# A change to a kernel

A Trainium2 kernel in Tile. Each change is traced through the code before it is run; then its result is given, and at the end why.

## The inputs

From the reference program:

~~~python
D_MODEL = 1024
BATCH = 1
SEQ = 512
DEPTH = 1
DEC_BATCH = 1
DEC_SEQ = 1024
PAST_LEN = 128
D_MIX = D_MODEL
D_ATTN = D_MIX // 2
D_POOL = D_MIX - D_ATTN
HEAD_DIM = 64
N_HEADS = D_ATTN // HEAD_DIM
N_KV_HEADS = 2
GROUP = N_HEADS // N_KV_HEADS
D_Q = N_HEADS * HEAD_DIM
D_KV = N_KV_HEADS * HEAD_DIM
POOL_WINDOWS = (2, 4, 8, 16)
N_POOL_GROUPS = len(POOL_WINDOWS)
POOL_GROUP_DIM = D_POOL // N_POOL_GROUPS
D_IN = D_Q + 2 * D_KV + D_POOL
D_FF = 4 * D_MODEL
GRID_W = 64
ROPE_THETA = 10000.0
Q_BLOCK = 128
EPS = 1e-6
N_MOD = 6
kernel_name = "hymba_attn_pool_encoder"
_first_inputs = setup_inputs
_drawn_inputs = setup_inputs
def setup_inputs(seed: int = 0) -> dict:
    key = jax.random.key(seed)
    ks = jax.random.split(key, 20)
    f32 = jnp.float32
    def nrm(k, shape, scale):
        return jax.random.normal(k, shape, f32) * scale
    def gain(k, shape):
        return 1.0 + 0.02 * jax.random.normal(k, shape, f32)
    return {
        "x_prompt": nrm(ks[0], (BATCH, SEQ, D_MODEL), 1.0),
        "x_sample": nrm(ks[1], (DEC_BATCH, DEC_SEQ, D_MODEL), 1.0),
        "c_prompt": nrm(ks[2], (BATCH, D_MODEL), 1.0),
        "c_sample": nrm(ks[3], (DEC_BATCH, D_MODEL), 1.0),
        "w_ada": nrm(ks[4], (DEPTH, D_MODEL, N_MOD * D_MODEL), 0.5 * D_MODEL ** -0.5),
        "b_ada": nrm(ks[5], (DEPTH, N_MOD * D_MODEL), 0.01),
        "g_pre_mix": gain(ks[6], (DEPTH, D_MODEL)),
        "g_post_mix": gain(ks[7], (DEPTH, D_MODEL)),
        "g_pre_mlp": gain(ks[8], (DEPTH, D_MODEL)),
        "g_post_mlp": gain(ks[9], (DEPTH, D_MODEL)),
        "w_in": nrm(ks[10], (DEPTH, D_MODEL, D_IN), D_MODEL ** -0.5),
        "g_q": gain(ks[11], (DEPTH, HEAD_DIM)),
        "g_k": gain(ks[12], (DEPTH, HEAD_DIM)),
        "w_pool": nrm(ks[13], (DEPTH, N_POOL_GROUPS, POOL_GROUP_DIM, POOL_GROUP_DIM), POOL_GROUP_DIM ** -0.5),
        "pool_scale": gain(ks[14], (DEPTH, D_POOL)),
        "w_out": nrm(ks[15], (DEPTH, D_MIX, D_MODEL), D_MIX ** -0.5),
        "w_ff1": nrm(ks[16], (DEPTH, D_MODEL, D_FF), D_MODEL ** -0.5),
        "w_ff2": nrm(ks[17], (DEPTH, D_FF, D_MODEL), D_FF ** -0.5),
    }
def setup_inputs(seed=0):
    import zlib
    import numpy as np
    out = dict(_first_inputs(seed))
    spreads = {}
    factors = {'b_ada': 3.901,
     'g_pre_mix': 8.0,
     'g_post_mix': 23.143,
     'g_pre_mlp': 98.729,
     'g_post_mlp': 105.773,
     'g_q': 118.64,
     'g_k': 121.396,
     'pool_scale': 68.161}
    for name, (base, spread) in spreads.items():
        noise = np.random.default_rng([zlib.crc32(name.encode()), seed]).standard_normal(out[name].shape)
        drawn = base * np.exp(spread * noise) if base else spread * noise
        out[name] = __import__('jax').numpy.asarray(drawn.astype(out[name].dtype))
    for name, factor in factors.items():
        out[name] = (out[name] * factor).astype(out[name].dtype)
    return out
def setup_inputs(seed=0):
    import zlib
    import numpy as np
    out = dict(_drawn_inputs(seed))
    spreads = {}
    factors = {'g_pre_mlp': 2.675, 'g_post_mlp': 2.771, 'g_q': 8.0, 'g_k': 8.0}
    for name, (base, spread) in spreads.items():
        noise = np.random.default_rng([zlib.crc32(name.encode()), seed]).standard_normal(out[name].shape)
        drawn = base * np.exp(spread * noise) if base else spread * noise
        out[name] = __import__('jax').numpy.asarray(drawn.astype(out[name].dtype))
    for name, factor in factors.items():
        out[name] = (out[name] * factor).astype(out[name].dtype)
    return out
~~~

## The kernel

This version passes the check below. Parts that the changes do not touch are left out, as marked.

~~~python
from contextlib import ExitStack
import concourse.bass as bass
import concourse.tile as tile
from concourse import mybir
from concourse._compat import with_exitstack
F32 = mybir.dt.float32
F32R = mybir.dt.float32r
I32 = mybir.dt.int32
BF16 = mybir.dt.bfloat16
AF = mybir.ActivationFunctionType
AL = mybir.AluOpType
AX = mybir.AxisListType
PSUM = bass.MemoryType.PSUM
KB = 8
NFB = 32
# ... lines 16 to 19 left out
def weave(fg, bgs):
    credit = [0.0] * len(bgs)
    for _ in fg:
        for i, (bg, rate) in enumerate(bgs):
            credit[i] += rate
            while credit[i] >= 1.0:
                credit[i] -= 1.0
                next(bg, None)
def drain(g):
    for _ in g:
        pass
def chain(*gs):
    for g in gs:
        yield from g
@with_exitstack
def hymba_encoder_layer(ctx, tc, xp, xs, ns_, vec, gqk, rope, edge, ident_in, w_ada_c,
                        w_in_k, w_in, w_pool, w_out, w_ff1, w_ff2, yp, ys):
    nc = tc.nc
    T = {0: 512, 1: 1024}
    NH = {0: 1, 1: 2}
    X = {0: xp, 1: xs}
    Y = {0: yp, 1: ys}
    def open_pool(name, bufs=1, **kw):
        g = tc.tile_pool(name=name, bufs=bufs, reuse_waits="tile", **kw)
        p = g.__enter__()
        return p, (lambda: g.__exit__(None, None, None))
    def open_each(prefix, n, **kw):
        ps = [open_pool(f"{prefix}{i}", **kw) for i in range(n)]
        def close():
            for _, c in reversed(ps):
                c()
        return [p for p, _ in ps], close
    const = ctx.enter_context(tc.tile_pool(name="const", bufs=1))
    rpool = ctx.enter_context(tc.tile_pool(name="rpool", bufs=2))
# ... lines 54 to 67 stand in the diff
    vt = const.tile([128, NV], F32, name="vt")
    dma(vt, vec)
    ident = const.tile([128, 128], F32, name="ident")
    dma(ident, ident_in)
    ones = const.tile([128, 128], F32, name="ones")
    nc.vector.memset(ones, 1.0)
    mod = const.tile([128, 48, 2], F32, name="mod")
    a_mix = const.tile([128, KB, 2], F32, name="a_mix")
    a_mlp = const.tile([128, KB, 2], F32, name="a_mlp")
    gg_mix = const.tile([128, KB, 2], F32, name="gg_mix")
    gg_mlp = const.tile([128, KB, 2], F32, name="gg_mlp")
    edge_t = const.tile([128, 4, 2, 8], F32, name="edge_t")
    wp = const.tile([128, 4, 128], F32, name="wp")
    def bvec(off, n):
        return vt[:, off:off + n].unsqueeze(2).to_broadcast([128, n, 2])
    sc = const.tile([128, 2, KB], F32, name="sc")
    cvt = vt[:, V_C:V_C + 16].rearrange("p (c k) -> p c k", c=2)
    nc.scalar.activation(out=sc, in_=cvt, func=AF.Exp, scale=-1.0)
    nc.vector.tensor_scalar(sc, sc, 1.0, None, op0=AL.add)
    nc.vector.reciprocal(sc, sc)
    nc.vector.tensor_tensor(sc, sc, cvt, AL.mult)
    def load_raw(src, n=1024):
        r = rpool.tile([128, 1024], F32, tag="raw", name="raw")
        dma(r[:, :n], src)
        return r
    wp_ = [None]
    def load_w(src, n=1024, dst=None):
        r = load_raw(src, n)
        if dst is None:
            fh, fl = (wp_[0].tile([128, 1024], F32R, tag=t, name=t)[:, :n] for t in ("wh", "wl"))
        else:
            fh, fl = dst()
        nc.scalar.activation(out=fh, in_=r[:, :n], func=AF.Copy)
        nc.vector.tensor_tensor(fl, r[:, :n], fh.bitcast(F32), AL.subtract)
        return tuple(f.rearrange("p (k m) -> p k m", m=128) for f in (fh, fl))
    w_seq = []
    w_ready = []
    AHEAD = 2
    def next_w():
        while w_seq and len(w_ready) < AHEAD + 1:
            w_ready.append(load_w(*w_seq.pop(0)))
        return w_ready.pop(0)
    def mm_tile():
        return ps_mm.tile([128, 512], F32, tag="mm", name="mm")
    def block(ps, wh, wl, acts, ks=range(KB)):
        for i, k in enumerate(ks):
            ah, al = acts[k]
            nc.tensor.matmul(ps, lhsT=wh[:, k, :], rhs=ah, start=(i == 0), stop=False)
            nc.tensor.matmul(ps, lhsT=wh[:, k, :], rhs=al, start=False, stop=False)
            nc.tensor.matmul(ps, lhsT=wl[:, k, :], rhs=ah, start=False, stop=(i == len(ks) - 1))
            if i % 2 or i == len(ks) - 1:
                yield
    def rsqrt_small(out, ms, shape, pool, tag):
        t = pool.tile(shape, F32, tag=tag + "t", name="rs_t")
        nc.vector.tensor_scalar(out.bitcast(I32), ms.bitcast(I32), -0.5, MAGIC, op0=AL.mult, op1=AL.add)
        for _ in range(3):
            nc.vector.tensor_tensor(t, out, out, AL.mult)
            nc.vector.scalar_tensor_tensor(t, t, -0.5, ms, op0=AL.mult, op1=AL.mult)
            nc.vector.scalar_tensor_tensor(out, t, 1.5, out, op0=AL.add, op1=AL.mult)
    def norm_bc(ms, n=4):
        rs = st_p.tile([128, n], F32, tag="nv_rs", name="nv_rs")
        rsqrt_small(rs, ms, [128, n], st_p, "nv")
# ... lines 130 to 133 left out
        rt = st_p.tile([128, n * 128], F32, tag="nv_R", name="nv_R")
        nc.scalar.activation(out=rt, in_=r, func=AF.Copy)
        return rt
    def square_sums(m, sq, first, last):
        n = m.shape[1]
        for j in range(n):
            nc.tensor.matmul(m[:, j, :], lhsT=sq[:, j * 128:(j + 1) * 128], rhs=ones,
                             start=first and j == 0, stop=last and j == n - 1)
    def sums_tile(n=4):
        return ps_m.tile([128, n, 128], F32, tag="m", name="nv_m")
    def norm_sums(m):
        n = m.shape[1]
        ms = st_p.tile([128, n], F32, tag="nv_ms", name="nv_ms")
        nc.vector.tensor_scalar(ms, m[:, :, 0], 1.0 / 1024.0, EPS, op0=AL.mult, op1=AL.add)
        return norm_bc(ms, n)
    def norm_vec(sqs):
        m = sums_tile(sqs[0].shape[1] // 128)
        for i, sq in enumerate(sqs):
            square_sums(m, sq, i == 0, i == len(sqs) - 1)
        return norm_sums(m)
    def sumsq_add(ss, src, m, eng):
        sq = ss if m == 0 else st_p.tile([128, 512], F32, tag="sq", name="sq")[:, :src.shape[-1]]
        nc.scalar.activation(out=sq, in_=src, func=AF.Square)
        if 0 < m < KB - 1:
            eng.tensor_tensor(ss, ss, sq, AL.add)
        return sq
    def modulate(xt, R, a, sh, hh, hl, pin=False, eng=None):
        (eng or nc.vector).tensor_tensor(xt, xt, R, AL.mult)
        ins = nc.scalar.activation(out=xt, in_=xt, func=AF.Identity, bias=sh, scale=a)
        if pin:
            tc.keep_in_program_order(ins)
        nc.scalar.activation(out=hh, in_=xt, func=AF.Copy)
        nc.vector.tensor_tensor(hl, xt, hh.bitcast(F32), AL.subtract)
    def gemv_part(c, jb, r, cb, out):
        return nc.vector.tensor_tensor_reduce(out=out, in0=r, in1=cb, op0=AL.mult, op1=AL.add,
                                              scale=1.0, scalar=0.0, accum_out=mod[:, jb, c:c + 1])
    def mod_mix(c, k):
        mc = mod[:, k:k + 9:8, c]
        nc.vector.tensor_tensor(mc, mc, vt[:, V_B + k:V_B + k + 9:8], AL.add)
        nc.vector.scalar_tensor_tensor(a_mix[:, k, c:c + 1], mod[:, 8 + k, c:c + 1], 1.0,
                                       vt[:, V_GPM + k:V_GPM + k + 1], op0=AL.add, op1=AL.mult)
    def gemv_done(c, j0):
        mc = mod[:, j0:j0 + 8, c]
        nc.vector.tensor_tensor(mc, mc, vt[:, V_B + j0:V_B + j0 + 8], AL.add)
# ... lines 178 to 184 left out
    def gemv_cols(c, cb, lo=16, hi=48, pool=None):
        late = []
# ... lines 187 to 204 left out
        for hf in range(2):
# ... lines 206 to 215 left out
    pq, pq_close = open_pool("pq", side="right")
    pd, pd_close = open_pool("pd", side="right")
    pc, pc_close = open_each("pc", 3, side="right")
    pa, pa_close = open_pool("pa")
# ... lines 220 to 259 left out
    def raw_tile():
        return rpool.tile([128, 1024], F32, tag="raw", name="raw")
    def make_h(c, hf, pool):
        R = R_t[c, hf]
# ... lines 264 to 273 left out
        for k in range(KB):
            if hf == 0:
                mod_mix(c, k)
            hh = pool[k].tile([128, 512], F32R, name=f"hh{hf}_{k}")
            hl = pool[k].tile([128, 512], F32R, name=f"hl{hf}_{k}")
# ... lines 279 to 281 left out
            modulate(x2[:, k % 2], R, a_mix[:, k, c:c + 1], mod[:, k, c:c + 1], hh, hl,
                     eng=nc.gpsimd if hf and k > 3 else nc.vector)
            h_t[c, hf, k] = (hh, hl)
            yield
    def evac(ps, t=None):
        t = st_p.tile([128, 512], F32, tag="ss", name="xT") if t is None else t
# ... lines 288 to 294 left out
    def qk_post(c, hf, xT, blk):
# ... lines 296 to 299 left out
        sq = st_p.tile([128, 512], F32, tag="sq", name="sqh")
# ... lines 301 to 313 left out
        t2 = tmp("t2", "t2")
# ... lines 315 to 321 left out
        hl = inp.tile([128, 2, 512], F32R, tag="rh", name="rh", bufs=2)
        nc.scalar.activation(out=hl[:, 0], in_=tt, func=AF.Copy)
        nc.vector.tensor_tensor(hl[:, 1], tt, hl[:, 0].bitcast(F32), AL.subtract)
        sl = slice(hf * 512, (hf + 1) * 512)
# ... lines 326 to 348 left out
    def u_load(g, f, u):
        lo, hi = (8, 528) if f == 0 else (0, 520)
# ... lines 351 to 384 left out
            po = st_p.tile([128, 512], F32, tag="sq", name="po")
# ... lines 386 to 389 left out
    def in_proj_p():
# ... lines 391 to 396 left out
        ss = st_p.tile([128, 512], F32, tag="ss", name="ss")
# ... lines 398 to 401 left out
        for k in range(KB):
            if k == 0:
                nc.scalar.activation(out=ss, in_=hp[k], func=AF.Square)
            else:
                sq = st_p.tile([128, 512], F32, tag="sq", name="sq")
                nc.scalar.activation(out=sq, in_=hp[k], func=AF.Square)
                nc.vector.tensor_tensor(ss, ss, sq, AL.add)
        R = norm_vec([ss])
        late = []
# ... lines 411 to 415 left out
        for k in range(KB):
            g = []
            for jb in (k, 8 + k):
# ... lines 419 to 421 left out
                ins = gemv_part(0, jb, r, cb0, junk)
# ... lines 423 to 451 left out
        for g in range(1, 4):
            w = pc[3 - g].tile([128, 8, 128], F32, name=f"pu{g}")
            dma(w, w_in[6 + g].rearrange("p k m -> p (k m)"))
            ps = mm_tile()
# ... lines 456 to 466 left out
    def in_proj_s():
        pend = []
        ws = {}
        for blk, hf in [(b, f) for f in range(2) for b in S_IN[:3]] + [(b, f) for b in S_IN[3:] for f in range(2)]:
            if hf == 0:
                ws[blk] = next_w()
            wh, wl = ws[blk]
            ps = mm_tile()
# ... lines 475 to 488 left out
    def attention(c, pool):
# ... lines 490 to 494 left out
        def qk(u, h):
# ... lines 496 to 524 left out
            else:
                nc.vector.tensor_scalar(pr, pr, den, None, op0=AL.mult)
            state[u][h] = pr
        def tr(u, h, f):
            pr = state[u][h]
            t = ps_t.tile([128, 4, 128], F32, tag="t", name="pT")
            for k in range(4):
                nc.tensor.transpose(t[:, k, :], pr[:, (4 * f + k) * 128:(4 * f + k + 1) * 128], ident)
            hi = state[u]["ph"][:, 4 * f:4 * f + 4, h, :]
            lo = state[u]["pl"][:, 4 * f:4 * f + 4, h, :]
            nc.scalar.activation(out=hi, in_=t, func=AF.Copy)
            nc.vector.tensor_tensor(lo, t, hi.bitcast(F32), AL.subtract)
        def pv(u):
            qb, j = units[u]
            kv = j // 2
            st = state.pop(u)
            x = ps_x.tile([128, 2, 128], F32, tag="x", name="x")
            for k in range(nkb):
# ... lines 543 to 545 left out
                if k % 4 == 3:
                    yield
            ao = pool.tile([128, 2, 128], F32, tag="ao", name="ao", bufs=2)
            nc.scalar.activation(out=ao, in_=x, func=AF.Copy)
            put(a_d[c][j].rearrange("h p d t -> (p d) h t")[:, :, qb * 128:(qb + 1) * 128], ao)
        nu = len(units)
        for i in range(2 * nu + 3):
            if i < 2 * nu:
                qk(i // 2, i % 2)
                yield
            if 1 <= i <= 2 * nu:
                for f in range(ns):
                    tr((i - 1) // 2, (i - 1) % 2, f)
                    yield
            if i >= 3 and i % 2 == 1:
                yield from pv((i - 3) // 2)
    ss_t = {}
    acc = {}
    hb = {}
    ring = [[], 0]
    land_ = [None, 0]
    def land():
        return land_[0].tile([128, 512], F32, tag="x", name="x", bufs=land_[1])
    def pair():
        pools, n = ring
        ring[1] += 1
        n %= sum(b for _, b in pools)
        for i, (pool, b) in enumerate(pools):
            if n < b:
                return tuple(pool.tile([128, 512], F32R, tag=f"f{t}{i}", name=f"f{t}", bufs=b) for t in "hl")
            n -= b
    def hi_lo(c, hf):
        return [(t[:, 0], t[:, 1]) for t in hb[c, hf]]
    def out_proj(c, hf):
        sl = slice(hf * 512, (hf + 1) * 512)
        acts = {}
        for k in (4, 5, 6, 7, 0, 1, 2, 3):
            if k < 4:
                if k < 2:
                    r, r2 = acc[c, hf][2 * k:2 * k + 2]
                else:
                    t = raw_tile()
                    r, r2 = t[:, 0:512], t[:, 512:1024]
                for p, z in enumerate((r, r2)):
                    for h in range(2):
                        dma(z[h * 64:h * 64 + 64], a_d[c][k, h, p, :, sl])
                nc.gpsimd.tensor_tensor(r, r, r2, AL.add)
            else:
                r = acc[c, hf][k]
                dma(r, p_d[c][k - 4, :, sl])
            hh, hl = pair()
            nc.scalar.activation(out=hh, in_=r, func=AF.Copy)
            nc.vector.tensor_tensor(hl, r, hh.bitcast(F32), AL.subtract)
            acts[k] = (hh, hl)
        yield
        ss = st_p.tile([128, 512], F32, tag="ss", name="ss")
        for m in range(KB):
            wh, wl = next_w()
            ps = mm_tile()
            yield from block(ps, wh, wl, acts, ks=(4, 5, 6, 7, 0, 1, 2, 3))
            nc.scalar.activation(out=acc[c, hf][m], in_=ps, func=AF.Copy)
            sq = sumsq_add(ss, acc[c, hf][m], m, nc.gpsimd)
        ss_t[c, hf] = ss, sq
    def out_post(c, hf):
        sl = slice(hf * 512, (hf + 1) * 512)
        R = norm_vec(ss_t[c, hf])
        yield
        sqs = []
        if c == 0:
            sums = sums_tile()
        else:
            ss = st_p.tile([128, 512], F32, tag="ss", name="ss2")
        for m in range(KB):
            mx = acc[c, hf][m]
            xt = land()
            dma(xt, X[c][m, :, sl])
            nc.vector.scalar_tensor_tensor(mx, mx, gg_mix[:, m, c:c + 1], R, op0=AL.mult, op1=AL.mult)
            (nc.gpsimd if c == 0 and m in (3, 5, 7) else nc.vector).tensor_tensor(mx, mx, xt, AL.add)
            put(x1_d[c][m, :, sl], mx)
            if c == 0:
                nc.scalar.activation(out=xt, in_=mx, func=AF.Square)
                sqs.append(xt)
                if m > 1:
                    square_sums(sums, sqs[m - 2], m == 2, False)
            else:
                sq = sumsq_add(ss, mx, m, nc.gpsimd)
            yield
        if c == 0:
            for m in (KB - 2, KB - 1):
                square_sums(sums, sqs[m], False, m == KB - 1)
            R2 = norm_sums(sums)
# ... lines 637 to 712 stand in the diff
        steps = range(0, KB, g)
        xts = {}
        def load(m):
            xts[m] = land()
            dma(xts[m].rearrange("p (m t) -> p m t", m=g), x1_d[c][m:m + g, :, sl].rearrange("m p t -> p m t"))
        for m in steps[:lands]:
            load(m)
        R = norm_vec(sqs)
        yield
        for m in steps:
            if m not in xts:
                load(m)
            for i in range(g):
                a = acc[c, hf][m + i][:, t0:t0 + n]
                xt = xts[m][:, i * n:i * n + n]
                out = a if g == 1 else xt
                gg = gg_mlp[:, m + i, c:c + 1]
                if (m + i) % (2 if g == 1 else 3) == 1:
                    nc.scalar.activation(out=a, in_=a, func=AF.Copy, scale=gg)
                    nc.gpsimd.tensor_tensor(a, a, R, AL.mult)
                    nc.gpsimd.tensor_tensor(out, a, xt, AL.add)
                else:
                    nc.vector.scalar_tensor_tensor(a, a, gg, R, op0=AL.mult, op1=AL.mult)
                    nc.vector.tensor_tensor(out, a, xt, AL.add)
                yield
                yield
            dma(Y[c][m:m + g, :, sl].rearrange("m p t -> p m t"),
                (a if g == 1 else xts[m]).rearrange("p (m t) -> p m t", m=g))
    posts = []
    rest = []
    def run_posts():
        while posts:
            for _ in posts.pop(0):
                yield
    cb1 = pa.tile([128, 1024], F32, name="cb1")
    ip = in_proj_p()
    for _ in range(20):
        next(ip)
    setup_rest()
    weave(ip, [(chain(pre_norm(0), pre_norm(1)), 0.32)])
    for z in (pb_close, pa_close, pc_close, pd_close):
        z()
    wpool = ctx.enter_context(tc.tile_pool(name="wpool", bufs=3, reuse_waits="tile"))
    wp_[0] = wpool
    hs, hs_close = open_each("hs", 2 * KB)
# ... lines 758 to 768 stand in the diff
            yield
    weave(chain(first_w(1), make_h(1, 0, hs0), first_w(2)), [(rest[0], 0.5)])
    drain(rest[0])
    pq_close()
    drain(make_h(1, 1, hs1))
    att0, att0_close = open_pool("att0", side="right")
    bg = attention(0, att0)
    gv = gemv_cols(0, cb0, 16, 40, inp)
    gv = chain([0] * 5, gv)
    bg = chain([0] * 6, bg)
    weave(in_proj_s(), [(bg, 1.2), (gv, 0.28)])
    drain(bg)
    drain(gv)
    att0_close()
    attp_close()
    inp_close()
    hs_close()
# ... lines 786 to 795 stand in the diff
    land_[:] = f0, 4
    att1, att1_close = open_pool("att1", side="right")
    bg = attention(1, att1)
    cb = f0.tile([128, 1056], F32, name="cb")
    weave(out_proj(0, 0), [(bg, 0.5)])
    def gemv_rest():
        make_cb(0, cb[:, 0:1024])
        yield from gemv_cols(0, cb[:, 0:1024], 40)
        make_cb(1, cb[:, 0:1024])
        yield from gemv_cols(1, cb[:, 0:1024])
        for g in range(4):
            yield from u_post(1, g, (cb[:, 0:528], cb[:, 528:1056]))
# ... lines 808 to 848 stand in the diff
def _layout(i):
    import numpy as np
    def a(name):
        return np.asarray(i[name])
    def cols(v):
        return v.reshape(-1, 128).T
    def xt(v):
        return v[0].T.reshape(8, 128, -1)
    def stat(w):
        k, m = w.shape
        return w.reshape(k // 128, 128, m // 128, 128).transpose(2, 1, 0, 3)
    w_ada = a("w_ada")[0]
    w_in = a("w_in")[0]
    rows = (np.arange(1024) // 64).astype(np.float32)
    colp = (np.arange(1024) % 64).astype(np.float32)
    inv = (np.float32(1.0) / (np.float32(10000.0) ** (np.arange(16, dtype=np.float32) / np.float32(16)))).astype(np.float32)
    ang = np.concatenate([rows[:, None] * inv, colp[:, None] * inv], axis=1).astype(np.float32)
# ... lines 866 to 873 left out
    out = {
        "xp": xt(a("x_prompt")), "xs": xt(a("x_sample")),
        "ns_": a("x_sample")[0].reshape(8, 128, 1024),
        "vec": np.concatenate([cols(a(n)[0]) for n in ("g_pre_mix", "g_post_mix", "g_pre_mlp", "g_post_mlp",
                                                       "pool_scale", "b_ada", )]
                              + [cols(a("c_prompt")[0]), cols(a("c_sample")[0])], axis=1),
# ... lines 880 to 885 left out
        "w_out": stat(a("w_out")[0]), "w_ff1": stat(a("w_ff1")[0]), "w_ff2": stat(a("w_ff2")[0]),
    }
    return {k: np.ascontiguousarray(v) for k, v in out.items()}
def kernel(**inputs):
    import numpy as np
    import concourse.bacc as bacc
    from concourse.bass_utils import run_bass_kernel_spmd
# ... lines 893 to 895 left out
    for n in _ORDER:
        feed[f"in_{n}"] = arrs[n]
        args.append(nc.dram_tensor(f"in_{n}", arrs[n].shape, mybir.dt.from_np(arrs[n].dtype), kind="ExternalInput").ap())
    for n, t in (("yp", 512), ("ys", 1024)):
        args.append(nc.dram_tensor(f"out_{n}", (8, 128, t), F32, kind="ExternalOutput").ap())
# ... lines 901 to 904 left out
    return tuple(np.ascontiguousarray(res[f"out_{n}"].reshape(1024, t).T[None])
                 for n, t in (("yp", 512), ("ys", 1024)))
~~~

## The check

Each version is built for the chip and then run in the instruction-level simulator with its race detector on. The run must end, and the outputs must be finite and agree with the reference within bounds. A version can fail by a data race, a semaphore race, a deadlock, NaN or inf, wrong values, a read of memory that it has not written, or a refusal by the build. The simulator fills memory that was never written with NaN and refuses most reads of bytes that still belong to an earlier tile. Tile gives a tile its slot at its first write; tiles of one tag take their slots in the order in which the code first writes them, while other ready work may be reordered; a deadlock over slots is found when the kernel is built.

## Change 1, to the kernel above

~~~diff
--- before.py
+++ after.py
@@ -54,14 +54,17 @@
     st_p = ctx.enter_context(tc.tile_pool(name="stats", bufs=2))
     dram = ctx.enter_context(tc.tile_pool(name="dram", bufs=1, space=bass.MemoryType.DRAM))
     ps_mm = ctx.enter_context(tc.tile_pool(name="ps_mm", bufs=2, space=PSUM))
-    ps_s = ctx.enter_context(tc.tile_pool(name="ps_s", bufs=1, space=PSUM))
-    ps_t = ctx.enter_context(tc.tile_pool(name="ps_t", bufs=2, space=PSUM))
-    ps_x = ctx.enter_context(tc.tile_pool(name="ps_x", bufs=1, space=PSUM))
     ps_m = ctx.enter_context(tc.tile_pool(name="ps_m", bufs=1, space=PSUM))
+    ps_s, ps_s_close = open_pool("ps_s", space=PSUM)
+    ps_t, ps_t_close = open_pool("ps_t", bufs=2, space=PSUM)
+    ps_x, ps_x_close = open_pool("ps_x", space=PSUM)
     q_d = {c: dram.tile([4, 64, 2, 2, T[c]], F32, name=f"q_d{c}") for c in (0, 1)}
     a_d = {c: dram.tile([4, 2, 2, 64, T[c]], F32, name=f"a_d{c}") for c in (0, 1)}
     p_d = {c: dram.tile([4, 128, T[c]], F32, name=f"p_d{c}") for c in (0, 1)}
     u_d = dram.tile([4, 128, 1024], F32, name="u_d")
+    f_d = dram.tile([7, 14, 128, 512], F32, name="f_d")
+    fl_d = dram.tile([2, 4, 128, 512], F32, name="fl_d")
+    s1_d = dram.tile([16, 128, 512], F32, name="s1_d")
     x1_d = {c: dram.tile([8, 128, T[c]], F32, name=f"x1_d{c}") for c in (0, 1)}
     dma = nc.sync.dma_start
     put = nc.scalar.dma_start
@@ -637,76 +640,381 @@
         else:
             R2 = norm_vec([ss, sq])
         yield
+        if c == 1 and hf == 1:
+            yield from combine_h(R2)
+            return
         for m, (hh, hl) in enumerate(hi_lo(c, hf)):
-            modulate(acc[c, hf][m], R2, a_mlp[:, m, c:c + 1], mod[:, 24 + m, c:c + 1], hh, hl, pin=c == 1 and hf == 1)
-            yield
-    def ffn_ops(c, groups, split):
-        allh = [(hf, 0, 512) for hf in range(NH[c])]
+            modulate(acc[c, hf][m], R2, a_mlp[:, m, c:c + 1], mod[:, 24 + m, c:c + 1], hh, hl)
+            yield
+    def ffn_ops(groups):
         ops = []
         g0 = done = 0
-        def ff1(fb, hfs):
-            ops.append(((w_ff1[fb],), fb, None, hfs))
         for gi, G in enumerate(groups):
             first, last = gi == 0, gi == len(groups) - 1
-            if first and split:
-                for h in allh:
-                    for fb in range(G):
-                        ff1(fb, [h])
-                done = G
             while done < min(g0 + G + 1, NFB):
-                ff1(done, allh)
+                ops.append(((w_ff1[done],), done, None))
                 done += 1
-            if last and split:
-                for h in allh[:-1] + [(NH[c] - 1, 0, 256), (NH[c] - 1, 256, 256)]:
-                    for m in range(KB):
-                        w = None
-                        if h[0] == 0:
-                            w = (w_ff2[m, :, g0:g0 + G, :], G * 128) + \
-                                ((lambda m=m: tuple(hb[c, 0][m][:, i, :G * 128] for i in range(2)),) if m > 2 else ())
-                        ops.append((w, None, (m, g0, G, first, last), [h]))
-            else:
-                for m in range(KB):
-                    ops.append(((w_ff2[m, :, g0:g0 + G, :], G * 128), None, (m, g0, G, first, last), allh))
+            for m in range(KB):
+                ops.append(((w_ff2[m, :, g0:g0 + G, :], G * 128), None, (m, g0, G, first, last)))
             g0 += G
         return ops
-    def ffn(c, pool, ops, fin, last_group):
+    def sumsq_last(c, hf, m, t0, n, fin):
+        a = acc[c, hf][m][:, t0:t0 + n]
+        if m == 0 and t0 == 0:
+            ss_t[c, hf] = st_p.tile([128, 512], F32, tag="ss", name="ssf")
+        ss = ss_t[c, hf][:, t0:t0 + n]
+        sq = sumsq_add(ss, a, m, nc.vector)
+        if m == KB - 1:
+            fin((c, hf, [ss, sq], t0, n))
+    def ffn(c, ops, fin):
         f_t = {}
-        kept = {}
-        for w, fb, cols, hfs in ops:
-            if w is None:
-                wh, wl = kept[cols[0]]
+        for w, fb, cols in ops:
+            wh, wl = next_w()
+            ps = mm_tile()
+            if fb is not None:
+                yield from block(ps, wh, wl, hi_lo(c, 0))
+                r = land()
+                fh, fl = pair()
+                nc.scalar.activation(out=r, in_=ps, func=AF.Relu)
+                nc.scalar.activation(out=fh, in_=r, func=AF.Square)
+                nc.gpsimd.tensor_tensor(r, r, r, AL.mult)
+                nc.vector.tensor_tensor(fl, r, fh.bitcast(F32), AL.subtract)
+                f_t[fb] = (fh, fl)
+                continue
+            m, g0, G, first, last = cols
+            a = acc[c, 0][m]
+            yield from block(ps, wh, wl, [f_t[g0 + i] for i in range(G)], range(G))
+            if first:
+                nc.scalar.activation(out=a, in_=ps, func=AF.Copy)
             else:
-                wh, wl = next_w()
-            for hf, t0, n in hfs:
+                nc.vector.tensor_tensor(a, a, ps, AL.add)
+            if last:
+                sumsq_last(c, 0, m, 0, 512, fin)
+    P1, P2, P5, P6, P3, P7, P4 = range(7)
+    SGROUPS = ((0, 4), (8, 4), (16, 3), (22, 3))
+    LAST0 = 28
+    PAIRS = [(g0 + i, g0 + G + i) for g0, G in SGROUPS for i in range(G)] + [(28, 30), (29, 31)]
+    NE = 6
+    hop = {}
+    stage_ = [None]
+    def stage():
+        return stage_[0].tile([128, 512], F32, tag="x", name="x", bufs=12)
+    def prod(ps, w, b, start=True):
+        wh, wl = w
+        n = len(b)
+        for k, (bh, bl) in enumerate(b):
+            for i, (x, y) in enumerate(((wh, bh), (wh, bl), (wl, bh))):
+                nc.tensor.matmul(ps, lhsT=x[:, k, :], rhs=y, start=start and k == i == 0,
+                                 stop=k == n - 1 and i == 2, skip_group_check=not start)
+            if k % 2 or k == n - 1:
+                yield
+    def split(hi, lo, x, eng=None):
+        nc.scalar.activation(out=hi, in_=x, func=AF.Copy)
+        (eng or nc.vector).tensor_tensor(lo, x, hi.bitcast(F32), AL.subtract)
+    def combine_h(R2):
+        a0, a1 = acc[1, 0], acc[1, 1]
+        for k in range(4):
+            for m in (k, k + 4):
+                nc.vector.tensor_tensor(a1[m], a1[m], R2, AL.mult)
+                ins = nc.scalar.activation(out=a1[m], in_=a1[m], func=AF.Identity, bias=mod[:, 24 + m, 1:2],
+                                           scale=a_mlp[:, m, 1:2])
+                tc.keep_in_program_order(ins)
+            b11, b21, b12, b22 = a0[k], a0[k + 4], a1[k], a1[k + 4]
+            yield
+            def put_op(p, x, eng=None):
+                t = hop[p][k]
+                split(t[:, 0], t[:, 1], x, eng)
+            nc.vector.tensor_tensor(b11, b12, b11, AL.subtract)
+            t2 = stage()
+            put_op(P5, b11)
+            nc.vector.tensor_tensor(t2, b22, b11, AL.subtract)
+            yield
+            put_op(P6, t2)
+            nc.gpsimd.tensor_tensor(b12, b22, b12, AL.subtract)
+            put_op(P3, b22)
+            yield
+            nc.gpsimd.tensor_tensor(b21, b21, t2, AL.subtract)
+            put_op(P7, b12)
+            yield
+            hop[P4].append(eb[k].tile([128, 2, 512], F32R, tag="a", name="hT"))
+            put_op(P4, b21)
+            yield
+    def hops(p):
+        return [(t[:, 0], t[:, 1]) for t in hop[p]]
+    wt = []
+    def w_half(n=512):
+        if not wt:
+            wt.extend(wp_[0].tile([128, 1024], F32R, tag=t, name=t) for t in ("wh", "wl"))
+            return tuple(t[:, :n] for t in wt)
+        h = tuple(t[:, 512:512 + n] for t in wt)
+        wt.clear()
+        return h
+    def w_whole(x):
+        wt.clear()
+        h, l = (wp_[0].tile([128, 1024], F32R, tag=t, name=t) for t in ("wh", "wl"))
+        split(h, l, x)
+        return [tuple(f[:, i * 512:(i + 1) * 512].rearrange("p (k m) -> p k m", m=128) for f in (h, l))
+                for i in range(2)]
+    def ff1_weights(fa, fb, early, late):
+        ra = load_raw(w_ff1[fa])
+        if not late:
+            p1, p2 = w_whole(ra)
+            yield P1, p1
+            yield P2, p2
+        if early:
+            return
+        rb = load_raw(w_ff1[fb])
+        a11, a12, a21, a22 = ra[:, 0:512], ra[:, 512:1024], rb[:, 0:512], rb[:, 512:1024]
+        s12 = s_tile()
+        s43 = s_tile()
+        nc.gpsimd.tensor_tensor(s12[:, 0:512], a21, a22, AL.add)
+        nc.gpsimd.tensor_tensor(s12[:, 512:1024], s12[:, 0:512], a11, AL.subtract)
+        p5, p6 = w_whole(s12)
+        yield P5, p5
+        yield P6, p6
+        nc.gpsimd.tensor_tensor(s43[:, 0:512], a12, s12[:, 512:1024], AL.subtract)
+        nc.gpsimd.tensor_tensor(s43[:, 512:1024], a11, a21, AL.subtract)
+        p3, p7 = w_whole(s43)
+        yield P3, p3
+        yield P7, p7
+        h, l = (wp_[0].tile([128, 1024], F32R, tag=t, name=t)[:, :512] for t in ("wh", "wl"))
+        split(h, l, a22)
+        yield P4, tuple(f.rearrange("p (k m) -> p k m", m=128) for f in (h, l))
+    n_s = [0]
+    def s_tile():
+        n_s[0] += 1
+        return ed[n_s[0] % 4].tile([128, 1024], F32, tag="a", name="sw")
+    def ff1_s(both):
+        seq = [(e, True, False) for e in range(NE)] + [(i, False, i < NE) for i in range(len(PAIRS))]
+        gens = [(i, ff1_weights(*PAIRS[i], early, late)) for i, early, late in seq]
+        ready = {}
+        order = []
+        for i, early, late in seq:
+            ps = [P1, P2] if early else ([] if late else [P1, P2]) + [P5, P6, P3, P7, P4]
+            order += [(i, p, early, late) for p in ps]
+        for n in range(len(order) - 1):
+            if order[n][1] == P4 and order[n + 1][1] in (P1, P5):
+                order[n], order[n + 1] = order[n + 1], order[n]
+        made = [0]
+        def prepare(upto):
+            while gens and made[0] < upto:
+                i, g = gens[0]
+                got = next(g, None)
+                if got is None:
+                    gens.pop(0)
+                    continue
+                ready[i, got[0]] = got[1]
+                made[0] += 1
+        bank = {}
+        s = {}
+        f = {}
+        def square(x, src):
+            nc.scalar.activation(out=x, in_=src, func=AF.Relu)
+            nc.vector.tensor_tensor(x, x, x, AL.mult)
+        for n, (i, p, early, late) in enumerate(order):
+            if n == 2 * NE:
+                both()
+            prepare(n + 4)
+            w = ready.pop((i, p))
+            if p in (P1, P6):
+                if p == P1 or late:
+                    bank[i, "a"] = ps_f.tile([128, 512], F32, tag="a", name="pa", bufs=3)
+            if p == P5:
+                bank[i, "c"] = ps_f.tile([128, 512], F32, tag="c", name="pc", bufs=2)
+            ps = mm_tile() if p == P2 else bank[i, "c" if p in (P5, P3) else "a"]
+            first = p in (P1, P2, P5) or (p == P6 and late)
+            yield from prod(ps, w, hops(p), first)
+            if p == P1:
+                s[1] = stage()
+                nc.scalar.activation(out=s[1], in_=ps, func=AF.Copy)
+                if early:
+                    dma(s1_d[i], s[1])
+            if p == P2:
+                c11 = stage()
+                nc.vector.tensor_tensor(c11, ps, s[1], AL.add)
+                square(c11, c11)
+                f[i, 0] = c11
+                if early:
+                    dma(f_dst(i, P1), c11)
+            if p == P5:
+                s[5] = stage()
+                if late:
+                    s["l", i] = stage()
+                    dma(s["l", i], s1_d[i])
+                    nc.vector.tensor_tensor(s[5], ps, s["l", i], AL.add)
+                else:
+                    nc.scalar.activation(out=s[5], in_=ps, func=AF.Copy)
+            if p == P6:
+                s[2] = stage()
+                if late:
+                    nc.vector.tensor_tensor(s[2], ps, s["l", i], AL.add)
+                else:
+                    nc.scalar.activation(out=s[2], in_=ps, func=AF.Copy)
+            if p == P3:
+                if late:
+                    pass
+                c12 = stage()
+                nc.vector.tensor_tensor(c12, ps, s[2], AL.add)
+                square(c12, c12)
+                f[i, 1] = c12
+            if p == P7:
+                c22 = stage()
+                nc.vector.tensor_tensor(c22, ps, s[5], AL.add)
+                square(c22, c22)
+                f[i, 3] = c22
+            if p == P4:
+                c21 = stage()
+                if late:
+                    nc.vector.tensor_tensor(c21, ps, s.pop(("l", i)), AL.add)
+                    square(c21, c21)
+                else:
+                    square(c21, ps)
+                f[i, 2] = c21
+                ff2_factors(i, late, *(f.pop((i, q), None) for q in range(4)))
+    def f_dst(i, p):
+        return f_d[p, i]
+    def ff2_factors(i, late, f11, f12, f21, f22):
+        if i >= 14:
+            for q, x in enumerate((f11, f12, f21, f22)):
+                dma(fl_d[i - 14, q], x)
+            return
+        if late:
+            f11 = stage()
+            dma(f11, f_d[P1, i])
+        else:
+            dma(f_d[P1, i], f11)
+        dma(f_d[P2, i], f21)
+        dma(f_d[P3, i], f22)
+        t1, t2, t4 = stage(), stage(), stage()
+        nc.gpsimd.tensor_tensor(t1, f12, f11, AL.subtract)
+        dma(f_d[P5, i], t1)
+        nc.gpsimd.tensor_tensor(f12, f22, f12, AL.subtract)
+        dma(f_d[P7, i], f12)
+        nc.gpsimd.tensor_tensor(t2, f22, t1, AL.subtract)
+        dma(f_d[P6, i], t2)
+        nc.gpsimd.tensor_tensor(t4, f21, t2, AL.subtract)
+        dma(f_d[P4, i], t4)
+    def ff2_s(pools, fin):
+        fop, wra, wrb, wrx, accp = pools
+        Q = {(p, j): accp[p * 4 + j].tile([128, 512], F32, name=f"q{p}_{j}") for p in range(7) for j in range(4)}
+        ra, rb, rx, fo = {}, {}, {}, {}
+        steps = [(g, p, j) for g in range(len(SGROUPS)) for p in range(7) for j in range(4)]
+        base = [sum(G for _, G in SGROUPS[:g]) for g in range(len(SGROUPS))]
+        def load_a(g, j, which):
+            if g == len(SGROUPS):
+                return
+            g0, G = SGROUPS[g]
+            m, pool, d = (2 * j, wra, ra) if which == "a" else (2 * j + 1, wrb, rb)
+            t = pool[j].tile([128, 1024], F32, name=f"wr{which}{j}")[:, :2 * G * 128]
+            dma(t.rearrange("p (k m) -> p k m", m=128), w_ff2[m, :, g0:g0 + 2 * G, :])
+            d[g, j] = t
+        def quads(g, j):
+            n = SGROUPS[g][1] * 128
+            return ra[g, j][:, :n], ra[g, j][:, n:], rb[g, j][:, :n], rb[g, j][:, n:]
+        def sums(g, j):
+            a11, a12, a21, a22 = quads(g, j)
+            n = SGROUPS[g][1] * 128
+            s1 = wrx[j].tile([128, 512], F32, name=f"wx{j}")[:, :n]
+            rx[g, j] = s1
+            nc.gpsimd.tensor_tensor(s1, a21, a22, AL.add)
+            nc.gpsimd.tensor_tensor(a21, a11, a21, AL.subtract)
+            nc.gpsimd.tensor_tensor(a11, s1, a11, AL.subtract)
+            nc.gpsimd.tensor_tensor(a12, a12, a11, AL.subtract)
+        ready = {}
+        todo = list(steps)
+        def prepare(n):
+            while todo and len(ready) < n:
+                g, p, j = todo.pop(0)
+                n_ = SGROUPS[g][1] * 128
+                src = rx[g, j] if p == P5 else (rb if p in (P7, P4) else ra)[g, j]
+                src = src if p == P5 else src[:, n_:] if p in (P2, P3, P4) else src[:, :n_]
+                h, l = w_half(n_)
+                split(h, l, src)
+                ready[g, p, j] = tuple(f.rearrange("p (k m) -> p k m", m=128) for f in (h, l))
+        fseq = [(g, p, i) for g in range(len(SGROUPS)) for p in range(7) for i in range(0, SGROUPS[g][1], 2)]
+        def load_f():
+            if not fseq:
+                return
+            g, p, i = fseq.pop(0)
+            n = min(2, SGROUPS[g][1] - i)
+            r = raw_tile()[:, :n * 512]
+            b = base[g] + i
+            dma(r.rearrange("p (i t) -> p i t", i=n), f_d[p, b:b + n].rearrange("i p t -> p i t"))
+            t = fop.tile([128, 2, 1024], F32R, tag="f", name="fo", bufs=6)
+            split(t[:, 0, :n * 512], t[:, 1, :n * 512], r)
+            fo.setdefault((g, p), []).extend((t[:, 0, q * 512:(q + 1) * 512], t[:, 1, q * 512:(q + 1) * 512])
+                                             for q in range(n))
+        for j in range(4):
+            load_a(0, j, "a")
+        load_f()
+        load_f()
+        for j in range(4):
+            load_a(0, j, "b")
+        for n, (g, p, j) in enumerate(steps):
+            if p == P2:
+                sums(g, j)
+            if p == P7:
+                load_a(g + 1, j, "a")
+            if p == P1 and g:
+                load_a(g, j, "b")
+            prepare(4)
+            if j in (0, 2):
+                load_f()
+            ps = mm_tile() if n % 3 == 0 else ps_f.tile([128, 512], F32, tag="a", name="pq", bufs=3)
+            yield from prod(ps, ready.pop((g, p, j)), fo[g, p])
+            q = Q[p, j]
+            if g == 0:
+                nc.scalar.activation(out=q, in_=ps, func=AF.Copy)
+            else:
+                nc.vector.tensor_tensor(q, q, ps, AL.add)
+            if g == len(SGROUPS) - 1:
+                yield from combine(p, j, Q)
+        for j in range(4):
+            acc[1, 0][2 * j], acc[1, 0][2 * j + 1] = Q[P2, j], Q[P4, j]
+            acc[1, 1][2 * j], acc[1, 1][2 * j + 1] = Q[P3, j], Q[P5, j]
+    def combine(p, j, Q):
+        def add(o, a, b):
+            nc.gpsimd.tensor_tensor(Q[o, j], Q[a, j], Q[b, j], AL.add)
+        if p == P2:
+            add(P2, P1, P2)
+        if p == P6:
+            add(P6, P1, P6)
+            add(P1, P6, P5)
+        if p == P3:
+            add(P3, P1, P3)
+        if p == P7:
+            add(P7, P6, P7)
+            add(P5, P7, P5)
+        if p == P4:
+            add(P4, P7, P4)
+        yield
+    def ff2_last(fop, kp, fin):
+        fo = {}
+        for i in range(2):
+            for hf in range(2):
+                r = raw_tile()
+                dma(r.rearrange("p (i t) -> p i t", i=2), fl_d[i, hf::2].rearrange("i p t -> p i t"))
+                t = fop.tile([128, 2, 1024], F32R, tag="f", name="fo", bufs=6)
+                split(t[:, 0], t[:, 1], r)
+                for q in range(2):
+                    fo[hf, i + 2 * q] = (t[:, 0, q * 512:(q + 1) * 512], t[:, 1, q * 512:(q + 1) * 512])
+        wk = {}
+        def load_k(m):
+            r = load_raw(w_ff2[m, :, LAST0:NFB, :], 512)[:, :512]
+            t = kp.tile([128, 2, 512], F32R, name=f"wk{m}")
+            split(t[:, 0], t[:, 1], r)
+            wk[m] = tuple(t[:, q].rearrange("p (k m) -> p k m", m=128) for q in range(2))
+        load_k(0)
+        load_k(1)
+        for hf, t0, n in ((0, 0, 512), (1, 0, 256), (1, 256, 256)):
+            for m in range(KB):
+                if hf == 0 and m + 2 < KB:
+                    load_k(m + 2)
                 ps = mm_tile()[:, :n]
-                if fb is not None:
-                    yield from block(ps, wh, wl, hi_lo(c, hf))
-                    r = land() if c == 0 else pool.tile([128, 512], F32, tag="r", name="r", bufs=2)
-                    fh, fl = pair()
-                    nc.scalar.activation(out=r, in_=ps, func=AF.Relu)
-                    nc.scalar.activation(out=fh, in_=r, func=AF.Square)
-                    nc.gpsimd.tensor_tensor(r, r, r, AL.mult)
-                    nc.vector.tensor_tensor(fl, r, fh.bitcast(F32), AL.subtract)
-                    f_t[fb, hf] = (fh, fl)
-                    continue
-                m, g0, G, first, last = cols
-                if last and (m, hf) == (0, 0):
-                    last_group()
-                sl = slice(t0, t0 + n)
-                a = acc[c, hf][m][:, sl]
-                yield from block(ps, wh, wl, [tuple(f[:, sl] for f in f_t[g0 + i, hf]) for i in range(G)], range(G))
-                if first:
-                    nc.scalar.activation(out=a, in_=ps, func=AF.Copy)
-                else:
-                    nc.vector.tensor_tensor(a, a, ps, AL.add)
-                if last:
-                    kept[m] = wh, wl
-                    if m == 0 and t0 == 0:
-                        ss_t[c, hf] = st_p.tile([128, 512], F32, tag="ss", name="ssf")
-                    ss = ss_t[c, hf][:, sl]
-                    sq = sumsq_add(ss, a, m, nc.vector)
-                    if m == KB - 1:
-                        fin((c, hf, [ss, sq], t0, n))
+                yield from prod(ps, wk[m], [tuple(x[:, t0:t0 + n] for x in fo[hf, k]) for k in range(4)])
+                a = acc[1, hf][m][:, t0:t0 + n]
+                nc.vector.tensor_tensor(a, a, ps, AL.add)
+                sumsq_last(1, hf, m, t0, n, fin)
     def finish(c, hf, sqs, t0=0, n=512, lands=4):
         sl = slice(hf * 512 + t0, hf * 512 + t0 + n)
         g = 512 // n
@@ -758,11 +1066,9 @@
     hs0, hs1 = hs[8:14] + hs[0:2], hs[2:8] + hs[14:16]
     w_seq += [(w_in[b],) for b in S_IN]
     w_seq += [(w_out[m],) for m in range(KB)]
-    p_ops = ffn_ops(0, [7, 7, 6, 6, 6], False)
+    p_ops = ffn_ops([7, 7, 6, 6, 6])
     w_seq += [op[0] for op in p_ops]
     w_seq += [(w_out[m],) for _ in range(2) for m in range(KB)]
-    s_ops = ffn_ops(1, [5, 5, 5, 5, 4, 4, 4], True)
-    w_seq += [op[0] for op in s_ops if op[0]]
     def first_w(n):
         for _ in range(n):
             w_ready.append(load_w(*w_seq.pop(0)))
@@ -786,10 +1092,11 @@
     def hb_tiles(pools, name):
         return [p.tile([128, 2, 512], F32R, name=f"{name}{i}") for i, p in enumerate(pools)]
     def acc_tiles(pools, name):
-        return [p.tile([128, 512], F32, name=f"{name}{i}") for i, p in enumerate(pools)]
+        ts = [p.tile([128, 2, 512], F32, tag="a", name=f"{name}{i}") for i, p in enumerate(pools)]
+        return [ts[m % 4][:, m // 4] for m in range(KB)]
     ea, ea_close = open_each("ea", KB)
-    eb, eb_close = open_each("eb", KB)
-    hb[0, 0] = hb[1, 1] = hb_tiles(ea, "hA")
+    eb, eb_close = open_each("eb", 4)
+    hb[0, 0] = hb[1, 0] = hb_tiles(ea, "hA")
     acc[0, 0] = acc[1, 1] = acc_tiles(eb, "accA")
     f0, f0_close = open_pool("f0")
     ring[:] = [(f0, 8)], 0
@@ -808,41 +1115,55 @@
     gv = gemv_rest()
     fin = []
     weave(out_post(0, 0), [(bg, 1.4)])
-    weave(ffn(0, f0, p_ops, fin.append, lambda: None), [(bg, 1.0), (gv, 0.35)])
+    weave(ffn(0, p_ops, fin.append), [(bg, 1.0), (gv, 0.35)])
     drain(bg)
     drain(gv)
     att1_close()
     attc_close()
     f0_close()
+    for z in (ps_x_close, ps_t_close, ps_s_close):
+        z()
+    ps_f = ctx.enter_context(tc.tile_pool(name="ps_f", bufs=1, space=PSUM, reuse_waits="tile"))
+    ed, ed_close = open_each("ed", 4)
+    f1, f1_close = open_pool("f1")
     fa, fa_close = open_pool("fa", side="right")
-    ed, ed_close = open_each("ed", KB, side="right")
-    fb, fb_close = open_pool("fb", side="right")
-    ec, ec_close = open_each("ec", KB)
-    f1, f1_close = open_pool("f1")
-    hb[1, 0] = hb_tiles(ec, "hB")
     acc[1, 0] = acc_tiles(ed, "accB")
-    ring[:] = [(fa, 8), (fb, 4)], 0
-    land_[:] = f1, 4
+    ring[:] = [(fa, 12)], 0
+    stage_[0] = f1
+    land_[:] = f1, 12
     weave(out_proj(1, 0), [(finish(*fin.pop()), 0.7)])
     weave(out_proj(1, 1), [(out_post(1, 0), 0.6)])
+    fa_close()
+    et, et_close = open_each("et", 16, side="right")
+    hop[P1], hop[P2] = hb[1, 0][:4], hb[1, 0][4:]
+    for n, p in enumerate((P5, P6, P3, P7)):
+        hop[p] = [et[4 * n + k].tile([128, 2, 512], F32R, name=f"h{p}_{k}") for k in range(4)]
+    hop[P4] = []
     op = out_post(1, 1)
+    weave(ff1_s(lambda: drain(op)), [(op, 1.25)])
+    et_close()
+    for z in (f1_close, ed_close, eb_close, ea_close):
+        z()
+    fop, fop_close = open_pool("fop")
+    wra, wra_close = open_each("wra", 4)
+    wrb, wrb_close = open_each("wrb", 4)
+    wrx, wrx_close = open_each("wrx", 4)
+    accp, accp_close = open_each("accp", 28, side="right")
+    drain(ff2_s((fop, wra, wrb, wrx, accp), None))
+    for z in (wrx_close, wrb_close, wra_close):
+        z()
+    kp, kp_close = open_pool("kp")
+    f2, f2_close = open_pool("f2")
+    land_[:] = f2, 8
     fin = []
-    right = [fb_close]
-    def last_group():
-        right.pop()()
-        fx, fx_close = open_pool("fx", side="right")
-        right.append(fx_close)
-        land_[:] = fx, 8
     def finished(a):
         fin.append(finish(*a, lands=8))
-    for _ in chain(ffn(1, f1, s_ops, finished, last_group), [0]):
-        next(op, None)
+    for _ in chain(ff2_last(fop, kp, finished), [0]):
         if fin and next(fin[0], 1) == 1:
             fin.pop(0)
-    drain(op)
     for f in fin:
         drain(f)
-    for z in (f1_close, ec_close, right[0], ed_close, fa_close, eb_close, ea_close):
+    for z in (f2_close, kp_close, fop_close, accp_close):
         z()
 _ORDER = ["xp", "xs", "ns_", "vec", "gqk", "rope", "edge", "ident", "w_ada_c", "w_in_k", "w_in", "w_pool",
           "w_out", "w_ff1", "w_ff2"]
~~~

### Trace

1. Hunks, in order.
 - PSUM pools: `ps_s`, `ps_t`, `ps_x` become closable. DRAM tiles `f_d`, `fl_d`, `s1_d` are new.
 - `out_post`: c=1, hf=1 goes to `combine_h`. `ffn` serves c=0 only.
 - New: `combine_h`, `ff1_s`, `ff2_factors`, `ff2_s`, `combine` (seven-product block multiplies), `ff2_last`, the helpers `split`, `prod`, `w_half`, `w_whole`, and rotating tags `a`, `c`, `f`.
 - Weight queue: the sample FFN entries are gone.
 - `acc_tiles`: four 4 KiB tiles, m in `ts[m % 4][:, m // 4]`. `hb[1, 0]` now shares `hA`.
 - Driver: new pools `ps_f`, `et`, `fop`, `wra`, `wrb`, `wrx`, `accp`, `kp`, `f2`.

2. PSUM. `ps_f` takes 3 + 2 = 5 banks, and `ps_mm` 2 plus `ps_m` 1 makes 8 in all. The closed pools held `ps_t` 2, `ps_x` 1 and `ps_s`. The `ps_s` shape is left out. Close order x, t, s mirrors the opening. The source of `r` in `norm_bc` is left out, so nothing is charged to it.

3. SBUF, does the new peak exceed the old? Old: ea 32, eb 16, ed 16, ec 32, fa 32, fb 16, f1 12 = 156 KiB. New `ff1_s`: ea 32, eb 16, ed 16, f1 24, et 64 = 152. `ff2_s`: fop 48, wra 16, wrb 16, wrx 8, accp 56 = 144. `ff2_last`: 48 + 56 + kp 32 + f2 16 = 152. `out_proj`: 32 + 16 + 16 + 24 + 48 = 136. No phase grows. Left closes run f1, ed, eb, ea and right closes are single, so the stacks match.

4. Old weaves with the shared tiles. `finish` for c=0 needs 18 resumptions; `out_proj(1, 0)` yields 1 + 32 = 33, times 0.7 gives 23. `out_post(1, 0)` has 18 yields; 33 × 0.6 gives 19 resumptions, so its last modulate is emitted before `op` starts. `hA` and `acc[1, 0]` are complete, and `modulate` leaves the modulated value in place in `acc[1, 0][m]`, which `combine_h` reads.

5. `combine_h` algebra. b11 := b12−b11 (T1, P5). t2 = b22−T1 (P6). b12 := b22−b12 (P7). b22 goes to P3. b21 := b21−t2 (P4, sign flipped). Each old value is read before it is overwritten. The `hT` tile in `eb[k]` replaces accA[k], whose halves k and k+4 had their last read in `put_op(P7, b12)` and earlier; `hT` is first written afterwards. That slot is free of later readers.

6. Is `s_tile` taking `ed` slots while `combine_h` still needs accB? The first call gives `ed[1]` and `ed[2]`. Product 12 (P5 of i=0) is prepared at n=9 by `prepare(n + 4)`. Nine products give 18 yields, ×1.25 = 22 resumptions of `op`. `op` has 1 + 8 + 1 = 10 yields and then 5 per k, so k=1 ends at 20. `s12` may write `ed[1]`. `s43` is only obtained at n=9; its first write comes with product 14, at n=11, after 22 yields and 27 resumptions, and k=2 ended at 25. A slot is given at first write, so both are safe. `ed[3]` is written for product 17, at n=14, after `both()` at n=12 drained `op`. The margin is thin but it holds.

7. Order of operands. n = 0..11 use only P1 and P2 with `hb[1, 0]`. At n=12 `both()` runs before `hops(P5)`. The swap moves P4(i) behind P1 or P5 of the next i; `ready` is keyed and `prepare(n + 4)` covers both.

8. PSUM accumulation in `ff1_s`. Non-late: bank a holds P1, then `first` False adds P6, P7, P4. The Trainium skill's PSUM page says a matmul without the first flag adds where the bit is set, and reads by other engines do not change bits; each tile has its own bank, so nothing clears it. c12 = (P5+P3) + U2, c22 = U2+P7 + P5, c21 = U2+P7+P4. Late: P6 starts the bank, `s[5]` = P5+P1, `s[2]` = P6+P1, c21 adds the reloaded P1. All four blocks agree. Tag a needs 2 of 3 buffers across the swap, c at most 2.

9. Tag `x`, 12 slots. Late peak at `t4`: c12, c22, c21, f11, t1, t2, t4 and the next i's two, 9. Non-late: c11 added, next `s[1]`, 8. Keys `s[1]`, `s[5]`, `s[2]` are consumed before being reassigned. No circular wait here.

10. Tags `wh`/`wl`, 3 slots. At P6: [P5P6], [P3P7], [P4]. At P3: [P3P7], [P4], next. At an early P2: 3. The fourth tile always follows the last matmul of the oldest. `raw`: ra and rb only, both finished before the next generator starts.

11. Factors. `ff2_factors` stores P1 f11, P2 f21, P3 f22, P5, P7, P6 and P4 by the same formulas. Indices are 0..13 for `f_d`; i = 14, 15 go to `fl_d`. For i<6 f_d[P1] is written early and read back later; every index read is written first.

12. `ff2_s`: does `sums` destroy a12 before P2 uses it? `sums(g, j)` runs at step 4+j; P2,j was split at step 1+j. P5,j is split at 5+j, after `rx` exists. P6 reads a11 (S2), P3 a12 (S4), P7 a21 (S3), P4 a22. `load_a(g+1, "a")` at 20+j follows the P3 split at 13+j; "b" at 28+j follows the P4 split at 21+j and precedes sums at 32+j. In group G=3 all slices are 384 wide, within written columns.

13. `load_f`: two ahead, then two per product, 4 live of 6; the G=3 split is 2 + 1. `w_half` at odd n spans 3 tiles. `combine`: Q[P2]=C11, Q[P3]=U4+P3, Q[P5]=U3+P5, Q[P4]=U3+P4, with P1 overwritten only after P6 took it. The mapping to `acc` rows 2j and 2j+1 is right. GpSimd touches only SBUF.

14. `ff2_last`: `hf::2` gives rows 28+i and 30+i, stored at k = i, i+2, matching `LAST0:NFB`. `ss` is allocated at m=0, t0=0. Eight `land` slots serve `lands=8`, and each finish is exhausted before the next begins.

15. Weighing. No printed line fails. The riskiest access is `s12`/`s43` in `ed` against accB in `combine_h`; it is closed by the 1.25 rate (22 ≥ 20, 27 ≥ 25). Remaining doubt: `skip_group_check`, rounding growth of the seven-product form, and the left-out `norm_bc` lines. The version is expected to pass.

Verdict before the run: it passes the check (chance of passing: 77 in 100).

### Result

The version passed the check. It also gave the right result on a Trainium2 chip.

## Why change 1 passed

A near version read memory that it had not written, or went out of bounds:

~~~text
RuntimeError: Attempt to read data for sbuf tensor h2_3_9510 (id: 1412) accessed memory that's potentially conflicting with
  - fl_8982 (line 578, id: 1342)
~~~

From that version to this one:

~~~diff
--- before.py
+++ after.py
@@ -785,5 +785,5 @@
         n_s[0] += 1
         return ed[n_s[0] % 4].tile([128, 1024], F32, tag="a", name="sw")
-    def ff1_s():
+    def ff1_s(both):
         seq = [(e, True, False) for e in range(NE)] + [(i, False, i < NE) for i in range(len(PAIRS))]
         gens = [(i, ff1_weights(*PAIRS[i], early, late)) for i, early, late in seq]
@@ -813,4 +813,6 @@
             nc.vector.tensor_tensor(x, x, x, AL.mult)
         for n, (i, p, early, late) in enumerate(order):
+            if n == 2 * NE:
+                both()
             prepare(n + 4)
             w = ready.pop((i, p))
@@ -1139,7 +1141,5 @@
     hop[P4] = []
     op = out_post(1, 1)
-    for _ in ff1_s():
-        next(op, None)
-    drain(op)
+    weave(ff1_s(lambda: drain(op)), [(op, 1.25)])
     et_close()
     for z in (f1_close, ed_close, eb_close, ea_close):
~~~

The weakest place is the first use of the P5 operands. `hop[P5]` tiles are written by `put_op` inside `combine_h`, which runs as background to `ff1_s`. The order in which the code issues the accesses decides what a read sees; a write issued later cannot feed it.

`op` yields 10 times before `combine_h` reaches its first `yield`, then 5 times per k. The P5 operand for k=3 is therefore written in resumption 27. Twelve early products give 24 yields.

The near version called `next(op, None)` once per yield. That makes 24 resumptions when the first P5 product starts, and 25 before its k=3 matmul. `h2_3` is that operand (P5 is 2, k is 3). It was read before its write, over bytes of an earlier `fl` tile, which is what the message says.

Here the rate 1.25 gives 30 resumptions in 24 yields, and `both()` at `n == 2 * NE` drains `op` before `hops(P5)` is read. Either alone puts the write first by count; only `both()` does so whatever the rate. Products 0 to 11 read only `hb[1, 0]`. The seven-product sums recombine to the plain block products.

The trace in hindsight. The forecast was right. Step 7 decided it: `both()` runs at n=12 before `hops(P5)`, and earlier products use only P1 and P2. Step 15 ranked the reuse of `ed` by `s12` as riskiest; the near version had only 18 resumptions at n=9, short of the 20 for k=1, and its message names `h2_3`, not `ed`. The result settles the doubts on `skip_group_check` and on rounding for this check and the tested chip run. Step 2 left the `ps_s` shape open; the build accepted the pools.

To carry over. When a background generator writes operands that a foreground generator reads, count the resumptions issued before the first read of each operand, the last k included, and look for a drain that forces the rest.
